# A change to a kernel

A Trainium2 kernel in Tile for eight cores. Each change is traced through the code before it is run; then its result is given, and at the end why.

## The inputs

From the reference program:

~~~python
D_MODEL = 1024
BATCH = 1
SEQ = 1024
DEPTH = 1
MEM_LEN = 256
MIX_WIDTH = D_MODEL
GDN_HEADS = 4
GDN_HEAD_DIM = 128
GDN_WIDTH = GDN_HEADS * GDN_HEAD_DIM
CFM_WIDTH = MIX_WIDTH - GDN_WIDTH
GDN_SHORT_CONV = 4
CHUNK = 64
CFM_KERNEL = 31
XATTN_HEADS = 4
XATTN_HEAD_DIM = D_MODEL // XATTN_HEADS
D_FF = 2816
FFN_CONV = 3
EPS = 1e-6
IN_COLS = 4 * GDN_WIDTH + 2 * GDN_HEADS + 2 * CFM_WIDTH
kernel_name = "hybrid_gdn_conformer_xattn_convffn"
_drawn_inputs = setup_float32
def setup_float32(seed: int = 0) -> dict:
    key = jax.random.key(0)
    ks = jax.random.split(key, 24)
    f32 = jnp.float32
    def nrm(k, shape, scale):
        return jax.random.normal(k, shape, f32) * scale
    x = nrm(ks[0], (BATCH, SEQ, D_MODEL), 1.0)
    mem = nrm(ks[1], (BATCH, MEM_LEN, D_MODEL), 1.0)
    norm_g = 1.0 + nrm(ks[2], (DEPTH, 6, D_MODEL), 0.05)
    w_in = nrm(ks[3], (DEPTH, D_MODEL, IN_COLS), D_MODEL ** -0.5)
    gdn_conv_w = nrm(ks[4], (DEPTH, GDN_SHORT_CONV, 3 * GDN_WIDTH), GDN_SHORT_CONV ** -0.5)
    gdn_a_log = jnp.log(jax.random.uniform(ks[5], (DEPTH, GDN_HEADS), f32, 1.0, 16.0))
    dt = jnp.exp(jax.random.uniform(ks[6], (DEPTH, GDN_HEADS), f32,
                                    math.log(1e-3), math.log(1e-1)))
    gdn_dt_bias = dt + jnp.log(-jnp.expm1(-dt))
    gdn_norm_g = 1.0 + nrm(ks[7], (DEPTH, GDN_HEAD_DIM), 0.05)
    cfm_dw_w = nrm(ks[8], (DEPTH, CFM_KERNEL, CFM_WIDTH), CFM_KERNEL ** -0.5)
    cfm_dw_b = nrm(ks[9], (DEPTH, CFM_WIDTH), 0.02)
    cfm_ln_g = 1.0 + nrm(ks[10], (DEPTH, CFM_WIDTH), 0.05)
    cfm_ln_b = nrm(ks[11], (DEPTH, CFM_WIDTH), 0.02)
    w_out = nrm(ks[12], (DEPTH, MIX_WIDTH, D_MODEL), MIX_WIDTH ** -0.5)
    mem_norm_g = 1.0 + nrm(ks[13], (DEPTH, D_MODEL), 0.05)
    xa_w_q = nrm(ks[14], (DEPTH, D_MODEL, D_MODEL), D_MODEL ** -0.5)
    xa_w_kv = nrm(ks[15], (DEPTH, D_MODEL, 2 * D_MODEL), D_MODEL ** -0.5)
    xa_w_o = nrm(ks[16], (DEPTH, D_MODEL, D_MODEL), D_MODEL ** -0.5)
    ffn_w_up = nrm(ks[17], (DEPTH, D_MODEL, 2 * D_FF), D_MODEL ** -0.5)
    ffn_conv_w = nrm(ks[18], (DEPTH, FFN_CONV, 2 * D_FF), FFN_CONV ** -0.5)
    ffn_conv_b = nrm(ks[19], (DEPTH, 2 * D_FF), 0.02)
    ffn_w_down = nrm(ks[20], (DEPTH, D_FF, D_MODEL), D_FF ** -0.5)
    return {"x": x, "mem": mem, "norm_g": norm_g, "w_in": w_in, "gdn_conv_w": gdn_conv_w,
            "gdn_a_log": gdn_a_log, "gdn_dt_bias": gdn_dt_bias, "gdn_norm_g": gdn_norm_g,
            "cfm_dw_w": cfm_dw_w, "cfm_dw_b": cfm_dw_b, "cfm_ln_g": cfm_ln_g, "cfm_ln_b": cfm_ln_b,
            "w_out": w_out, "mem_norm_g": mem_norm_g, "xa_w_q": xa_w_q, "xa_w_kv": xa_w_kv,
            "xa_w_o": xa_w_o, "ffn_w_up": ffn_w_up, "ffn_conv_w": ffn_conv_w,
            "ffn_conv_b": ffn_conv_b, "ffn_w_down": ffn_w_down}
def setup_float32(seed=0):
    import zlib
    import numpy as np
    out = dict(_drawn_inputs(seed))
    spreads = {}
    factors = {'cfm_ln_b': 4.841, 'ffn_conv_b': 4.067}
    for name, (base, spread) in spreads.items():
        noise = np.random.default_rng([zlib.crc32(name.encode()), seed]).standard_normal(out[name].shape)
        drawn = base * np.exp(spread * noise) if base else spread * noise
        out[name] = __import__('jax').numpy.asarray(drawn.astype(out[name].dtype))
    for name, factor in factors.items():
        out[name] = (out[name] * factor).astype(out[name].dtype)
    return out
def setup_inputs():
    return {k: jnp.asarray(v).astype(jnp.bfloat16) for k, v in setup_float32(0).items()}
~~~

## The kernel

This version passes the check below.

~~~python
import ml_dtypes
import numpy as np
import concourse.bass as bass
from concourse import mybir
AF = mybir.ActivationFunctionType
ALU = mybir.AluOpType
AX = mybir.AxisListType
BF = mybir.dt.bfloat16
F32 = mybir.dt.float32
G8 = [list(range(8))]
EPS = 1e-6
NEG = -30000.0
def input_shard_spec():
    return {}
def _const_bf():
    i = np.arange(128)
    blocks = [np.eye(128)]
    blocks.append(np.where(i[None, :] >= i[:, None], 0.0, NEG))
    for lv in range(7):
        s = 1 << lv
        same = (i[:, None] // (2 * s)) == (i[None, :] // (2 * s))
        lower = ((i[None, :] // s) % 2 == 1) & ((i[:, None] // s) % 2 == 0)
        m = (same & lower).astype(np.float64)
        blocks.append(-m if lv == 0 else m)
    return np.concatenate(blocks, axis=1).astype(ml_dtypes.bfloat16)
def _const_f32():
    i = np.arange(128)
    return np.concatenate([np.eye(128), (i[:, None] <= i[None, :]) * 1.0], axis=1).astype(np.float32)
def _const_core():
    t = np.zeros((8, 128, 2), np.float32)
    for c in range(8):
        t[c, :, 0] = 1.0 if c >= 4 else 0.0
        t[c, :, 1] = 1.0 if c >= 1 else 0.0
    return t
def kernel(tc, ins, outs):
    nc = tc.nc
    x = ins["x"][0]
    mem = ins["mem"][0]
    ng = ins["norm_g"][0]
    w_in = ins["w_in"][0].rearrange("(k p) c -> p k c", p=128)
    out = outs[0][0]
    pid_s = nc.sync.partition_id()
    hd_s = nc.sync.snap(pid_s % 4)
    hf_s = nc.sync.snap(pid_s // 4)
    pid_v = nc.vector.partition_id()
    hd_v = nc.vector.snap(pid_v % 4)
    hf_v = nc.vector.snap(pid_v // 4)
    prev_v = nc.vector.snap((pid_v + 7) % 8)
    V, S, P, T = nc.vector, nc.scalar, nc.gpsimd, nc.tensor
    D = nc.sync.dma_start
    DA = nc.scalar.dma_start
    import contextlib
    es = contextlib.ExitStack()
    with es:
        cst = es.enter_context(tc.sbuf_pool(name="cst", bufs=1))
        mid = es.enter_context(tc.sbuf_pool(name="mid", bufs=1))
        wp = es.enter_context(tc.sbuf_pool(name="wp", bufs=1))
        pP = es.enter_context(tc.psum_pool(name="pP", bufs=2))
        pC = es.enter_context(tc.psum_pool(name="pC", bufs=2))
        pN = es.enter_context(tc.psum_pool(name="pN", bufs=1))
        pS = es.enter_context(tc.psum_pool(name="pS", bufs=1))
        pF = es.enter_context(tc.psum_pool(name="pF", bufs=2))
        def mkps(pool, tag):
            def f(dt=F32):
                n = (512 if dt == F32 else 1024)
                return pool.tile([128, n], dt, name="ps" + tag, tag=tag)
            return f
        psP, psC, psN, psS, psF = mkps(pP, "P"), mkps(pC, "C"), mkps(pN, "N"), mkps(pS, "S"), mkps(pF, "F")
        s_send = mid.tile([128, 128], BF, name="s_send")
        s_recv = mid.tile([128, 8, 128], BF, name="s_recv")
        o_send = mid.tile([128, 8, 128], BF, name="o_send")
        o_recv = mid.tile([128, 8, 128], BF, name="o_recv")
        kv_send = mid.tile([128, 512], BF, name="kv_send")
        kv_all = mid.tile([128, 8, 512], BF, name="kv_all")
        hl_send = mid.tile([128, 16], BF, name="hl_send")
        hl_recv = mid.tile([128, 8, 16], BF, name="hl_recv")
        cctx = tc.collective(
            replica_groups=G8,
            shared_outs=[s_recv[:], o_recv[:], kv_all[:], hl_recv[:]],
            sems=4,
        )
        cc = cctx.__enter__()
        sem_s, sem_o, sem_kv, sem_hl = cc.sems
        cb = cst.tile([128, 9 * 128], BF, name="cb")
        cf = cst.tile([128, 256], F32, name="cf")
        cm = cst.tile([128, 2], F32, name="cm")
        cbd = nc.inline_tensor(_const_bf(), name="cbd")
        cfd = nc.inline_tensor(_const_f32(), name="cfd")
        cmd = nc.inline_tensor(_const_core(), name="cmd")
        ident = cb[:, 0:128]
        identf = cf[:, 0:128]
        Uf = cf[:, 128:256]
        dgc2 = wp.tile([128, 2, 31, 128], BF, name="dgc2", tag="C")
        w_q = wp.tile([128, 8, 1024], BF, name="w_q", tag="B")
        w_out = wp.tile([128, 8, 1024], BF, name="w_out", tag="A")
        epool = tc.sbuf_pool(name="early", bufs=1)
        ep = epool.__enter__()
        w_cfm = ep.tile([128, 8, 1024], BF, name="w_cfm")
        w_a = ep.tile([128, 8, 512], BF, name="w_a")
        w_ab = ep.tile([128, 8, 8], BF, name="w_ab")
        xt = [ep.tile([128, 1024], BF, name=f"xt{n}", tag="xt", bufs=4) for n in range(4)]
        xh = ep.tile([32, 1024], BF, name="xh")
        rows1 = ep.tile([124, 128], BF, name="rows1")
        rows2 = ep.tile([12, 128], BF, name="rows2")
        rowsg = ep.tile([8, 128], BF, name="rowsg")
        rows2b = ep.tile([37, 128], BF, name="rows2b")
        rows3 = ep.tile([88, 128], BF, name="rows3")
        rows4 = ep.tile([88, 128], BF, name="rows4")
        memt = [ep.tile([128, 1024], BF, name=f"memt{m}", tag="xt", bufs=4) for m in range(2)]
        w_kv = ep.tile([128, 8, 256], BF, name="w_kv")
        dt_b = ep.tile([128, 8], BF, name="dt_b")
        wa_v = w_in[:, :, 0:2048].rearrange("p k (b c) -> p k b c", b=4)
        wa_t = w_a[:].rearrange("p k (b c) -> p k b c", b=4)
        def load_wa(k0, k1, b0, b1):
            for b in range(b0, b1):
                D(out=wa_t[:, k0:k1, b, :], in_=wa_v[:, k0:k1, b, bass.ds(hd_s * 128, 128)])
        warm = cst.tile([128, 1], F32, name="warm")
        V.memset(warm[:], 0.0)
        DA(out=cb[:, 0:128], in_=cbd[:, 0:128])
        S.activation(warm[:], warm[:], AF.Tanh)
        D(out=xt[0][:], in_=x[bass.ds(hf_s * 512, 128), :])
        D(out=cm[:], in_=cmd[bass.ds(pid_s, 1)].rearrange("a p f -> (a p) f"))
        D(out=xh[:], in_=x[bass.ds(hf_s * 480, 32), :])
        DA(out=rowsg[:], in_=ng[0].rearrange("(a p) -> a p", p=128))
        DA(out=w_ab[:], in_=w_in[:, :, 2048:2056])
        for n in range(1, 4):
            D(out=xt[n][:], in_=x[bass.ds(hf_s * 512 + 128 * n, 128), :])
        load_wa(0, 8, 1, 2)
        load_wa(0, 8, 0, 1)
        src = ins["gdn_conv_w"][0].rearrange("t (b c) -> t b c", b=3)
        for t in range(3):
            D(out=rows2[4 * t:4 * t + 4, :], in_=src[:, t, bass.ds(hd_s * 128, 128)])
        load_wa(0, 8, 2, 3)
        D(out=dt_b[:, 0:4], in_=ins["gdn_a_log"][0:1, :].to_broadcast([128, 4]))
        D(out=dt_b[:, 4:8], in_=ins["gdn_dt_bias"][0:1, :].to_broadcast([128, 4]))
        D(out=cf[:], in_=cfd[:, :])
        D(out=cb[:, 128:], in_=cbd[:, 128:])
        D(out=rows1[:], in_=ins["cfm_dw_w"][0].rearrange("t (b p) -> (t b) p", p=128))
        for kk in range(4):
            D(out=w_cfm[:, 2 * kk:2 * kk + 2, :], in_=w_in[:, 2 * kk:2 * kk + 2, 2056:3080])
        load_wa(0, 8, 3, 4)
        D(out=rows2b[0:4, :], in_=ins["cfm_dw_b"][0].rearrange("(a p) -> a p", p=128))
        D(out=rows2b[4:8, :], in_=ins["cfm_ln_g"][0].rearrange("(a p) -> a p", p=128))
        D(out=rows2b[8:12, :], in_=ins["cfm_ln_b"][0].rearrange("(a p) -> a p", p=128))
        D(out=rows2b[12:20, :], in_=ng[2].rearrange("(a p) -> a p", p=128))
        D(out=rows2b[20:28, :], in_=ng[4].rearrange("(a p) -> a p", p=128))
        D(out=rows2b[28:36, :], in_=ins["mem_norm_g"][0].rearrange("(a p) -> a p", p=128))
        D(out=rows2b[36:37, :], in_=ins["gdn_norm_g"][0:1, :])
        for m in range(2):
            D(out=memt[m][:], in_=mem[m * 128:(m + 1) * 128, :])
        wkv = ins["xa_w_kv"][0].rearrange("(k p) c -> p k c", p=128)
        D(out=w_kv[:, :, 0:128], in_=wkv[:, :, bass.ds(pid_s * 128, 128)])
        D(out=w_kv[:, :, 128:256], in_=wkv[:, :, bass.ds(pid_s * 128 + 1024, 128)])
        xres = mid.tile([128, 1024], BF, name="xres")
        g1b = mid.tile([128, 1024], BF, name="g1b")
        g3b = mid.tile([128, 1024], BF, name="g3b")
        g5b = mid.tile([128, 1024], BF, name="g5b")
        fcw = ins["ffn_conv_w"][0].rearrange("t (b p) -> (t b) p", p=128)
        wo_v = ins["w_out"][0].rearrange("(k p) c -> p k c", p=128)
        wq_v = ins["xa_w_q"][0].rearrange("(k p) c -> p k c", p=128)
        wxo_v = ins["xa_w_o"][0].rearrange("(k p) c -> p k c", p=128)
        for kk in (2, 3, 0, 1):
            D(out=w_out[:, 2 * kk:2 * kk + 2, :], in_=wo_v[:, 2 * kk:2 * kk + 2, :])
        D(out=xres[:], in_=x[bass.ds(pid_s * 128, 128), :])
        D(out=g1b[:], in_=ng[1:2, :].to_broadcast([128, 1024]))
        for kk in range(4):
            D(out=w_q[:, 2 * kk:2 * kk + 2, :], in_=wq_v[:, 2 * kk:2 * kk + 2, :])
        D(out=g3b[:], in_=ng[3:4, :].to_broadcast([128, 1024]))
        D(out=g5b[:], in_=ng[5:6, :].to_broadcast([128, 1024]))
        D(out=rows3[:], in_=fcw[0:88, :])
        D(out=rows4[0:44, :], in_=fcw[88:132, :])
        D(out=rows4[44:88, :], in_=ins["ffn_conv_b"][0].rearrange("(a p) -> a p", p=128))
        ones_b = cst.tile([128, 128], BF, name="ones_b")
        P.memset(ones_b[:], 1.0)
        ones_f = cst.tile([128, 128], F32, name="ones_f")
        P.memset(ones_f[:], 1.0)
        mhalf = cst.tile([128, 8], F32, name="mhalf")
        P.memset(mhalf[:], -0.5)
        P.memset(o_send[:], 0.0)
        cnt = [0]
        last_pow = [None]
        def rstd(ss, n, inv, pool, parts=128, eps=EPS):
            cnt[0] += 1
            t = pool.tile([128, n], F32, name=f"rs{cnt[0]}")
            V.tensor_scalar(t[:parts], ss, inv, eps, ALU.mult, ALU.add)
            r = pool.tile([128, n], F32, name=f"rr{cnt[0]}")
            last_pow[0] = P.tensor_tensor(r[:parts], t[:parts], mhalf[:parts, 0:n], ALU.pow)
            return r
        def prstd(ss, pool, parts=128):
            cnt[0] += 1
            r = pool.tile([128, 1], F32, name=f"rp{cnt[0]}")
            V.tensor_scalar_add(r[:parts], ss, EPS)
            r2 = pool.tile([128, 1], F32, name=f"rq{cnt[0]}")
            P.tensor_tensor(r2[:parts], r[:parts], mhalf[:parts, 0:1], ALU.pow)
            return r2
        def to_cols(rows, nrow, name, pool, psn):
            p = psn(BF)
            n = nrow
            T.transpose(p[:, 0:nrow], rows[0:nrow, :], cb[0:nrow, 0:nrow])
            t = pool.tile([128, n], F32, name=name)
            V.tensor_copy(t[:], p[:, 0:nrow])
            return t
        g0 = cst.tile([128, 8], F32, name="g0")
        xT = ep.tile([128, 8, 544], BF, name="xT")
        junk = ep.tile([128, 1024], BF, name="junk")
        ssx = ep.tile([128, 8], F32, name="ssx")
        def diag(dst, col, n, w):
            src_ = col if n is None else col[:, :, None].to_broadcast([128, n, w])
            pat = [[-1, w]] if n is None else [[0, n], [-1, w]]
            return P.affine_select(dst, src_, pattern=pat, compare_op=ALU.is_equal, fill=0.0, base=0, channel_multiplier=1)
        def norm_T(src, parts, col, dst_lo, mask=None, dve_sq=False):
            if dve_sq:
                V.scalar_tensor_tensor(junk[:parts], src, 1.0 / 1024, src, ALU.mult, ALU.mult, accum_out=ssx[:parts, col:col + 1])
            else:
                S.activation(junk[:parts], src, AF.Square, scale=1.0 / 32, accum_out=ssx[:parts, col:col + 1])
            r = prstd(ssx[:parts, col:col + 1], ep, parts)
            if mask is not None:
                P.tensor_tensor(r[:parts], r[:parts], mask, ALU.mult)
            dr = ep.tile([128, 128], BF, name="drx", tag="drx", bufs=2)
            P.affine_select(dr[:parts, :parts], r[:parts, 0:1].to_broadcast([parts, parts]), pattern=[[-1, parts]],
                            compare_op=ALU.is_equal, fill=0.0, base=0, channel_multiplier=1)
            for hv in range(2):
                p = (psP, psC)[hv]()
                pv = p[:].rearrange("p (k t) -> p k t", k=4)
                for k in range(4):
                    T.matmul(pv[:, k, 0:parts], src[:, (4 * hv + k) * 128:(4 * hv + k + 1) * 128], dr[:parts, :parts], start=True, stop=True)
                nd = 4 if hv == 0 else 2
                V.tensor_tensor(xT[:, 4 * hv:4 * hv + nd, dst_lo:dst_lo + parts], pv[:, 0:nd, 0:parts],
                                g0[:, 4 * hv:4 * hv + nd, None].to_broadcast([128, nd, parts]), ALU.mult)
                for k in range(nd, 4):
                    S.activation(xT[:, 4 * hv + k, dst_lo:dst_lo + parts], pv[:, k, 0:parts], AF.Copy, scale=g0[:, 4 * hv + k:4 * hv + k + 1])
        p0 = psS(BF)
        T.transpose(p0[:, 0:8], rowsg[0:8, :], cb[0:8, 0:8])
        V.tensor_copy(g0[:], p0[:, 0:8])
        norm_T(xh[:], 32, 7, 0, mask=cm[0:32, 0:1], dve_sq=True)
        norm_T(xt[0][:], 128, 0, 32)
        norm_T(xt[1][:], 128, 1, 160)
        norm_T(xt[2][:], 128, 2, 288)
        norm_T(xt[3][:], 128, 3, 416)
        pr2 = to_cols(rows2, 12, "pr2", ep, psS)
        V.tensor_scalar_mul(pr2[:], pr2[:], 0.5)
        dgq = ep.tile([128, 12, 128], BF, name="dgq")
        diag(dgq[:], pr2, 12, 128)
        zT = ep.tile([128, 3, 516], BF, name="zT")
        qkvT = ep.tile([128, 3, 4, 128], BF, name="qkvT")
        p = psC()
        for b in range(3):
            for k in range(8):
                T.matmul(p[:, 4 * b:4 * b + 3], w_a[:, k, b * 128:(b + 1) * 128], xT[:, k, 29:32], start=(k == 0), stop=(k == 7))
        V.tensor_copy(zT[:, :, 0:3], p[:, 0:12].rearrange("p (b t) -> p b t", b=3)[:, :, 0:3])
        dww = to_cols(rows1, 124, "dww", ep, psN)
        dwwb = ep.tile([128, 31, 4], BF, name="dwwb")
        V.tensor_scalar_mul(dwwb[:], dww[:].rearrange("p (t b) -> p t b", b=4), 0.5)
        pab = psS()
        pabv = pab[:, 0:32].rearrange("p (n c) -> p n c", n=4)
        for n in range(4):
            for k in range(8):
                T.matmul(pabv[:, n, :], xT[:, k, 32 + 128 * n:160 + 128 * n], w_ab[:, k, :], start=(k == 0), stop=(k == 7))
        zab = ep.tile([128, 4, 8], F32, name="zab")
        V.tensor_copy(zab[:], pabv)
        zz = ep.tile([128, 2, 4], F32, name="zz")
        V.tensor_scalar(zz[:, 0], zab[:, :, bass.ds(hd_v, 1)].rearrange("p n o -> p (n o)"),
                        dt_b[:, bass.ds(hd_v + 4, 1)], None, ALU.add)
        V.tensor_copy(zz[:, 1], zab[:, :, bass.ds(hd_v + 4, 1)].rearrange("p n o -> p (n o)"))
        sc = ep.tile([128, 2, 4], F32, name="sc")
        V.scalar_tensor_tensor(sc[:], zz[:], -1.0, zz[:], ALU.mult, ALU.min)
        ee = ep.tile([128, 2, 4], F32, name="ee")
        S.activation(ee[:], sc[:], AF.Exp)
        na = ep.tile([128, 4], F32, name="na")
        S.activation(na[:], dt_b[:, 0:4], AF.Exp)
        ll = ep.tile([128, 2, 4], F32, name="ll")
        S.activation(ll[:], ee[:], AF.Ln, bias=ones_f[:, 0:1])
        gneg = ep.tile([128, 4], F32, name="gneg")
        lnb = ep.tile([128, 4], F32, name="lnb")
        V.scalar_tensor_tensor(gneg[:], zz[:, 0], 0.0, ll[:, 0], ALU.max, ALU.add)
        V.scalar_tensor_tensor(lnb[:], zz[:, 1], 0.0, ll[:, 1], ALU.min, ALU.subtract)
        V.tensor_scalar(gneg[:], gneg[:], na[:, bass.ds(hd_v, 1)], -1.0, ALU.mult, ALU.mult)
        pgc = psS()
        T.matmul(pgc[:, 0:4], Uf, gneg[:], start=True, stop=True)
        T.matmul(pgc[:, 4:8], ones_f[:], gneg[:], start=True, stop=True)
        gcl = ep.tile([128, 2, 4], F32, name="gcl")
        V.tensor_copy(gcl[:], pgc[:, 0:8].rearrange("p (a n) -> p a n", a=2))
        vx = ep.tile([128, 5, 4], F32, name="vx")
        ngc = ep.tile([128, 4], F32, name="ngc")
        V.tensor_scalar_mul(ngc[:], gcl[:, 0], -1.0)
        V.tensor_add(vx[:, 0], gcl[:, 0], lnb[:])
        V.tensor_sub(vx[:, 1], gcl[:, 1], gcl[:, 0])
        V.tensor_copy(vx[:, 2], lnb[:])
        V.tensor_copy(vx[:, 3], gcl[:, 1])
        V.tensor_scalar_add(vx[:, 4], gcl[:, 0], float(np.log(128.0 ** -0.5)))
        fx = ep.tile([128, 5, 4], F32, name="fx")
        S.activation(fx[:], vx[:], AF.Exp)
        def expmat(rowv, name):
            dg = ep.tile([128, 4, 128], F32, name="dg" + name, tag="dg", bufs=1)
            diag(dg[:], rowv, 4, 128)
            pe = psS()
            pev = pe[:].rearrange("p (n t) -> p n t", n=4)
            T.matmul(pe[:], ident, cb[:, None, 128:256].to_broadcast([128, 4, 128]), start=True, stop=False)
            T.matmul(pe[:], ones_f[:], dg[:].rearrange("p n t -> p (n t)"), start=False, stop=True)
            e = ep.tile([128, 4, 128], BF, name="e" + name)
            for n in range(4):
                S.activation(e[:, n, :], pev[:, n, :], AF.Exp, bias=ngc[:, n:n + 1])
            return e
        e1 = expmat(vx[:, 0], "1")
        def evac(i, dst, srcv):
            (S.copy if i % 2 == 0 else V.tensor_copy)(dst, srcv)
        def proj(n):
            c0 = 32 + 128 * n
            p = psP()
            pv = p[:, 0:384].rearrange("p (b t) -> p b t", b=3)
            for b in (1, 0, 2):
                for k in range(8):
                    T.matmul(pv[:, b, :], w_a[:, k, b * 128:(b + 1) * 128], xT[:, k, c0:c0 + 128], start=(k == 0), stop=(k == 7))
            evac(0, zT[:, :, 3 + 128 * n:131 + 128 * n], pv)
        def conv(n):
            p2 = psC()
            pv2 = p2[:, 0:384].rearrange("p (b t) -> p b t", b=3)
            for b in range(3):
                for t in range(4):
                    T.matmul(pv2[:, b, :], dgq[:, 4 * b + t, :], zT[:, b, 128 * n + t:128 * n + t + 128], start=(t == 0), stop=(t == 3))
            th = ep.tile([128, 3, 128], BF, name="thq", tag="thq", bufs=2)
            S.activation(th[:], pv2, AF.Tanh)
            qk = qkvT[:, 0:2, n, :]
            V.scalar_tensor_tensor(qkvT[:, :, n, :], th[:], 1.0, pv2, ALU.add, ALU.mult)
            sq = ep.tile([128, 2, 128], BF, name="sq", tag="sq", bufs=2)
            V.tensor_mul(sq[:], qk, qk)
            pn = (psN, psS)[n % 2]()
            for b in range(2):
                T.matmul(pn[:, b:b + 1], sq[:, b, :], ones_b[:, 0:1], start=True, stop=True)
            r = rstd(pn[:, 0:2], 2, 1.0, ep)
            dr = ep.tile([128, 2, 128], BF, name="dr", tag="dr", bufs=2)
            last_pow[0] = diag(dr[:], r, 2, 128)
            T.matmul(pn[:, 0:256], ones_b[:], dr[:].rearrange("p b t -> p (b t)"), start=True, stop=True)
            V.tensor_tensor(qk, qk, pn[:, 0:256].rearrange("p (b t) -> p b t", b=2), ALU.mult)
        drm = []
        for m in range(2):
            S.activation(junk[:], memt[m][:], AF.Square, scale=1.0 / 32, accum_out=ssx[:, 4 + m:5 + m])
            r = prstd(ssx[:, 4 + m:5 + m], ep)
            dr = ep.tile([128, 128], BF, name=f"drm{m}")
            diag(dr[:], r[:, 0:1].to_broadcast([128, 128]), None, 128)
            drm.append(dr)
        for n in range(4):
            proj(n)
            conv(n)
        l2_pow = last_pow[0]
        e2 = expmat(vx[:, 4], "2")
        qT, kT, vT = qkvT[:, 0], qkvT[:, 1], qkvT[:, 2]
        KV = ep.tile([128, 4, 256], BF, name="KV")
        kd = ep.tile([128, 4, 128], BF, name="kd")
        qf = ep.tile([128, 4, 128], BF, name="qf")
        AT = ep.tile([128, 4, 128], BF, name="AT")
        wu = ep.tile([128, 4, 256], BF, name="wu")
        def msk(lv):
            return cb[:, None, 256 + lv * 128:384 + lv * 128].to_broadcast([128, 2, 128])
        idb2 = cb[:, None, 0:128].to_broadcast([128, 2, 128])
        BT = [[None] * 7, [None] * 7]
        Nm, Mm = [None, None], [None, None]
        def v2(p):
            return p[:, 0:256].rearrange("p (n t) -> p n t", n=2)
        def l_part(hh):
            sl = slice(2 * hh, 2 * hh + 2)
            pk = (psP, psC)[hh]()
            for n in range(2):
                T.matmul(pk[:, n * 128:(n + 1) * 128], kT[:, 2 * hh + n, :], kT[:, 2 * hh + n, :], start=True, stop=True)
            LT = ep.tile([128, 2, 128], BF, name=f"LT{hh}")
            V.tensor_tensor(LT[:], v2(pk), e1[:, sl, :], ALU.mult)
            nm = ep.tile([128, 2, 128], BF, name="Nm", tag=f"Nm{hh}", bufs=2)
            V.tensor_tensor(nm[:], LT[:], msk(0), ALU.mult)
            V.tensor_tensor(nm[:], nm[:], idb2, ALU.add)
            for lv in range(1, 7):
                BT[hh][lv] = ep.tile([128, 2, 128], BF, name=f"BT{hh}{lv}", tag=f"BT{hh}", bufs=5)
                V.tensor_tensor(BT[hh][lv][:], LT[:], msk(lv), ALU.mult)
            pm = (psP, psC)[hh](BF)
            mm = ep.tile([128, 2, 128], BF, name="Mm", tag=f"Mm{hh}", bufs=2)
            for n in range(2):
                T.transpose(pm[:, n * 128:(n + 1) * 128], nm[:, n, :], ident)
            S.copy(mm[:], pm[:, 0:256].rearrange("p (n t) -> p n t", n=2))
            Nm[hh], Mm[hh] = nm, mm
        dgc = []
        for b in range(4):
            dgb = ep.tile([128, 31, 128], BF, name=f"dgc{b}") if b < 2 else dgc2[:, b - 2]
            with tc.issue_after(l2_pow.ins):
                for t0, t1 in ((0, 8), (8, 16), (16, 24), (24, 31)):
                    P.affine_select(dgb[:, t0:t1, :], dwwb[:, t0:t1, b:b + 1].to_broadcast([128, t1 - t0, 128]),
                                    pattern=[[0, t1 - t0], [-1, 128]], compare_op=ALU.is_equal, fill=0.0, base=0, channel_multiplier=1)
            dgc.append(dgb)
        l_part(0)
        l_part(1)
        pr = to_cols(rows2b, 37, "pr", cst, psS)
        dwb, lng, lnbi = pr[:, 0:4], pr[:, 4:8], pr[:, 8:12]
        g2, g4, gm, gng = pr[:, 12:20], pr[:, 20:28], pr[:, 28:36], pr[:, 36:37]
        V.tensor_scalar_mul(pr[:, 4:12], pr[:, 4:12], 0.5)
        V.tensor_scalar_mul(pr[:, 36:37], pr[:, 36:37], 0.5)
        for lv in range(1, 7):
            last = lv == 6
            X = [None, None]
            for hh in range(2):
                px = (psP, psC)[hh]()
                for n in range(2):
                    T.matmul(px[:, n * 128:(n + 1) * 128], BT[hh][lv][:, n, :], Mm[hh][:, n, :], start=True, stop=True)
                X[hh] = ep.tile([128, 2, 128], BF, name="X", tag=f"X{hh}", bufs=2)
                S.mul(X[hh][:], v2(px), -1.0)
            for hh in range(2):
                pn = (psP, psC)[hh]()
                if not last:
                    for n in range(2):
                        T.matmul(pn[:, 256 + n * 128:384 + n * 128], Nm[hh][:, n, :], X[hh][:, n, :], start=True, stop=False)
                        T.matmul(pn[:, 256 + n * 128:384 + n * 128], ident, Mm[hh][:, n, :], start=False, stop=True)
                for n in range(2):
                    T.matmul(pn[:, n * 128:(n + 1) * 128], X[hh][:, n, :], Nm[hh][:, n, :], start=True, stop=True)
                N2 = ep.tile([128, 2, 128], BF, name="Nm", tag=f"Nm{hh}", bufs=2)
                if not last:
                    M2 = ep.tile([128, 2, 128], BF, name="Mm", tag=f"Mm{hh}", bufs=2)
                    mv = pn[:, 256:512].rearrange("p (n t) -> p n t", n=2)
                    evac(hh, M2[:], mv)
                    Mm[hh] = M2
                V.tensor_tensor(N2[:], Nm[hh][:], v2(pn), ALU.add)
                Nm[hh] = N2
        def fb(i):
            return fx[:, i, :, None].to_broadcast([128, 4, 128])
        def tok(src):
            p = psN(BF)
            for n in range(4):
                T.transpose(p[:, n * 128:(n + 1) * 128], src[:, n, :], ident)
            return p[:, 0:512].rearrange("p (n t) -> p n t", n=4)
        pkt = tok(kT)
        V.tensor_tensor(KV[:, :, 0:128], pkt, fb(0), ALU.mult)
        V.tensor_tensor(kd[:], pkt, fb(1), ALU.mult)
        V.tensor_tensor(KV[:, :, 128:256], tok(vT), fb(2), ALU.mult)
        V.tensor_tensor(qf[:], tok(qT), fb(4), ALU.mult)
        for hh in range(2):
            pq = psN()
            for n in range(2):
                T.matmul(pq[:, n * 128:(n + 1) * 128], kT[:, 2 * hh + n, :], qT[:, 2 * hh + n, :], start=True, stop=True)
            V.tensor_tensor(AT[:, 2 * hh:2 * hh + 2, :], v2(pq), e2[:, 2 * hh:2 * hh + 2, :], ALU.mult)
        PT = ep.tile([128, 4, 128], BF, name="PT")
        for hh in range(2):
            pw = (psP, psC)[hh]()
            pwv = pw[:].rearrange("p (n t) -> p n t", n=2)
            for n in range(2):
                T.matmul(pwv[:, n, :], Nm[hh][:, n, :], KV[:, 2 * hh + n, :], start=True, stop=True)
            S.mul(wu[:, 2 * hh:2 * hh + 2, 0:128], pwv[:, :, 0:128], -1.0)
            V.tensor_copy(wu[:, 2 * hh:2 * hh + 2, 128:256], pwv[:, :, 128:256])
            pp = psN()
            ppv = v2(pp)
            for n in range(2 * hh, 2 * hh + 2):
                T.matmul(ppv[:, n - 2 * hh, :], wu[:, n, 0:128], kd[:, n, :], start=True, stop=True)
                V.scalar_tensor_tensor(PT[:, n, :], ident, fx[:, 3, n:n + 1], ppv[:, n - 2 * hh, :], ALU.mult, ALU.add)
        SG = [None] * 5
        for n in range(4):
            pc = psS()
            T.matmul(pc[:, 0:128], kd[:, n, :], wu[:, n, 128:256], start=True, stop=(n == 0))
            if n > 0:
                T.matmul(pc[:, 0:128], PT[:, n, :], SG[n][:, 0:128], start=False, stop=True)
            if n < 3:
                SG[n + 1] = ep.tile([128, 256], BF, name=f"SG{n + 1}")
                V.tensor_copy(SG[n + 1][:, 0:128], pc[:, 0:128])
                T.matmul(pc[:, 128:256], PT[:, n, :], SG[n][:, 128:256] if n > 0 else ident, start=True, stop=True)
                S.copy(SG[n + 1][:, 128:256], pc[:, 128:256])
            else:
                V.tensor_copy(s_send[:], pc[:, 0:128])
        inc = cc.remote_dma_broadcast_einops(s_recv[:], s_send[:], remote_sem=sem_s, repeat="R p f -> S p R f")
        cc.wait_inc(sem_s, inc, acquire=[s_recv[:]], expected_ns=2000)
        pqt = psP()
        pqtv = pqt[:].rearrange("p (n t) -> p n t", n=4)
        for n in range(4):
            T.matmul(pqtv[:, n, :], qf[:, n, :], ident, start=True, stop=False)
            T.matmul(pqtv[:, n, :], wu[:, n, 0:128], AT[:, n, :], start=False, stop=True)
        QT = ep.tile([128, 4, 128], BF, name="QT")
        S.copy(QT[:], pqtv)
        pqg = psP()
        pqgv = pqg[:].rearrange("p (n t) -> p n t", n=4)
        for n in range(1, 4):
            T.matmul(pqgv[:, n, :], SG[n][:, 128:256], QT[:, n, :], start=True, stop=True)
        QG = ep.tile([128, 4, 128], BF, name="QG")
        S.copy(QG[:, 1:4, :], pqgv[:, 1:4, :])
        zg = ep.tile([128, 4, 128], BF, name="zg")
        for n in range(4):
            pgt = psF()
            for k in range(8):
                T.matmul(pgt[:, 0:128], xT[:, k, 32 + 128 * n:160 + 128 * n], w_a[:, k, 384:512], start=(k == 0), stop=(k == 7))
            tg = ep.tile([128, 128], BF, name="tg", tag="tg", bufs=4)
            S.activation(tg[:], pgt[:, 0:128], AF.Tanh, scale=0.5)
            zr = ep.tile([128, 128], BF, name="zr", tag="zr", bufs=4)
            S.copy(zr[:], pgt[:, 0:128])
            V.scalar_tensor_tensor(zg[:, n, :], tg[:], 1.0, zr[:], ALU.add, ALU.mult)
        s_in = ep.tile([128, 128], BF, name="s_in")
        s_in_i = V.tensor_scalar_mul(s_in[:], s_recv[:, bass.ds(hd_v, 1), :].rearrange("p o f -> p (o f)"), cm[:, 0:1])
        po = psP()
        pov = po[:].rearrange("p (n t) -> p n t", n=4)
        for n in range(4):
            T.matmul(pov[:, n, :], AT[:, n, :], wu[:, n, 128:256], start=True, stop=False)
            if n > 0:
                T.matmul(pov[:, n, :], QT[:, n, :], SG[n][:, 0:128], start=False, stop=False)
            po_i = T.matmul(pov[:, n, :], (QT if n == 0 else QG)[:, n, :], s_in[:], start=False, stop=True)
        sso = ep.tile([128, 4], F32, name="sso")
        og = ep.tile([128, 4, 128], BF, name="og")
        jko = ep.tile([128, 128], BF, name="jko")
        for n in range(4):
            S.activation(jko[:], pov[:, n, :], AF.Square, accum_out=sso[:, n:n + 1])
        V.tensor_tensor(og[:], pov, zg[:], ALU.mult)
        ro = rstd(sso[:], 4, 1.0 / 128, ep)
        V.tensor_tensor(o_send[:, bass.ds(hf_v * 4, 4), :], og[:], ro[:, :, None].to_broadcast([128, 4, 128]), ALU.mult)
        inc = cc.remote_dma_broadcast_einops(o_recv[:], o_send[:], remote_sem=sem_o, rearrange="R p S f -> S p R f")
        cc.wait_inc(sem_o, inc, acquire=[o_recv[:]], expected_ns=2000)
        xl = ep.tile([128, 8, 160], BF, name="xl", tag="dgq")
        V.tensor_copy(xl[:], xT[:, :, bass.ds(hd_v * 128, 160)])
        cg = ep.tile([128, 4, 160], BF, name="cg")
        for b in range(4):
            pa = psF()
            for half in (1, 0):
                col = half * 512 + b * 128
                for k in range(8):
                    T.matmul(pa[:, half * 160:half * 160 + 160], w_cfm[:, k, col:col + 128], xl[:, k, :], start=(k == 0), stop=(k == 7))
            th = ep.tile([128, 160], BF, name="th", tag="th", bufs=2)
            S.activation(th[:], pa[:, 160:320], AF.Tanh, scale=0.5)
            ca = ep.tile([128, 160], BF, name="ca", tag="ca", bufs=2)
            S.copy(ca[:], pa[:, 0:160])
            V.scalar_tensor_tensor(cg[:, b, :], th[:], 1.0, ca[:], ALU.add, ALU.mult)
        cv = ep.tile([128, 4, 128], BF, name="cv", tag="e1")
        for b in range(4):
            pcv = psF()
            with tc.issue_after(po_i.ins) if b >= 2 else contextlib.nullcontext():
                for t in range(31):
                    T.matmul(pcv[:, 0:128], dgc[b][:, t, :], cg[:, b, 2 + t:130 + t], start=(t == 0), stop=(t == 30))
            S.activation(cv[:, b, :], pcv[:, 0:128], AF.Identity, bias=dwb[:, b:b + 1])
        with tc.issue_after(s_in_i.ins):
            pmu = psF()
            for b in range(4):
                T.matmul(pmu[:, 0:128], ones_b[:], cv[:, b, :], start=(b == 0), stop=(b == 3))
            xc = ep.tile([128, 4, 128], F32, name="xc", tag="dg", bufs=1)
            V.scalar_tensor_tensor(xc[:], pmu[:, None, 0:128].to_broadcast([128, 4, 128]), -1.0 / 512, cv[:], ALU.mult, ALU.add)
            xs = ep.tile([128, 4, 128], BF, name="xs", tag="e2")
            S.activation(xs[:], xc[:], AF.Square)
            pvr = psF()
            for b in range(4):
                T.matmul(pvr[:, 128:129], xs[:, b, :], ones_b[:, 0:1], start=(b == 0), stop=(b == 3))
            rl = rstd(pvr[:, 128:129], 1, 1.0 / 512, ep)
            dl = ep.tile([128, 128], F32, name="dl")
            V.tensor_scalar_mul(dl[:], identf, rl[:, 0:1])
            T.matmul(pvr[:, 0:128], ones_f[:], dl[:], start=True, stop=True)
            V.tensor_tensor(xc[:], xc[:], pvr[:, None, 0:128].to_broadcast([128, 4, 128]), ALU.mult)
            cT = mid.tile([128, 4, 128], BF, name="cT")
            vc = ep.tile([128, 4, 128], BF, name="vc")
            tcf = ep.tile([128, 4, 128], BF, name="tcf")
            for b in range(4):
                V.tensor_scalar(vc[:, b, :], xc[:, b, :], lng[:, b:b + 1], lnbi[:, b:b + 1], ALU.mult, ALU.add)
            for b in range(4):
                S.activation(tcf[:, b, :], xc[:, b, :], AF.Tanh, scale=lng[:, b:b + 1], bias=lnbi[:, b:b + 1])
            V.scalar_tensor_tensor(cT[:], tcf[:], 1.0, vc[:], ALU.add, ALU.mult)
        ssr = cst.tile([128, 1], F32, name="ssr")
        S.activation(junk[:], xres[:], AF.Square, scale=1.0 / 32, accum_out=ssr[:, 0:1])
        V.tensor_scalar_add(ssr[:], ssr[:], EPS)
        mT = ep.tile([128, 8, 256], BF, name="mT", tag="zT")
        for m in range(2):
            dr = drm[m]
            for hv in range(2):
                p = psF()
                pv = p[:].rearrange("p (k t) -> p k t", k=4)
                for k in range(4):
                    T.matmul(pv[:, k, :], memt[m][:, (4 * hv + k) * 128:(4 * hv + k + 1) * 128], dr[:], start=True, stop=True)
                if hv == 0:
                    V.tensor_tensor(mT[:, 0:4, m * 128:(m + 1) * 128], pv, gm[:, 0:4, None].to_broadcast([128, 4, 128]), ALU.mult)
                else:
                    for k in range(4):
                        S.activation(mT[:, 4 + k, m * 128:(m + 1) * 128], pv[:, k, :], AF.Copy, scale=gm[:, 4 + k:5 + k])
        pkk = psF()
        for k in range(8):
            T.matmul(pkk[:, 0:256], w_kv[:, k, 0:128], mT[:, k, :], start=(k == 0), stop=(k == 7))
        for m in range(2):
            for k in range(8):
                T.matmul(pkk[:, 256 + m * 128:384 + m * 128], mT[:, k, m * 128:(m + 1) * 128], w_kv[:, k, 128:256], start=(k == 0), stop=(k == 7))
        S.copy(kv_send[:], pkk[:])
        inc = cc.remote_dma_broadcast_einops(kv_all[:], kv_send[:], remote_sem=sem_kv, repeat="R p f -> S p R f")
        cc.wait_inc(sem_kv, inc, acquire=[kv_all[:]])
        f3 = to_cols(rows3, 88, "f3", cst, psS)
        f4 = to_cols(rows4, 88, "f4", cst, psS)
        por = psN(BF)
        porv = por[:, 0:512].rearrange("p (n t) -> p n t", n=4)
        orv = ep.tile([128, 4, 128], BF, name="orv")
        V.tensor_copy(orv[:], o_recv[:, bass.ds(hf_v * 4, 4), :])
        for n in range(4):
            T.transpose(porv[:, n, :], orv[:, n, :], ident)
        oT = mid.tile([128, 4, 128], BF, name="oT")
        V.tensor_scalar_mul(oT[:], porv, gng[:, 0:1])
        y = [psC(), psC()]
        for j in range(2):
            for b in range(4):
                T.matmul(y[j][:], oT[:, b, :], w_out[:, b, j * 512:(j + 1) * 512], start=(b == 0), stop=False)
        for j in range(2):
            for b in range(4):
                T.matmul(y[j][:], cT[:, b, :], w_out[:, 4 + b, j * 512:(j + 1) * 512], start=False, stop=(b == 3))
        w_o = wp.tile([128, 8, 1024], BF, name="w_o", tag="C")
        for kk in range(4):
            D(out=w_o[:, 2 * kk:2 * kk + 2, :], in_=wxo_v[:, 2 * kk:2 * kk + 2, :])
        epool.__exit__(None, None, None)
        lpool = es.enter_context(tc.sbuf_pool(name="late", bufs=1, reuse_waits="tile"))
        wup_v = ins["ffn_w_up"][0].rearrange("(k p) c -> p k c", p=128)
        wdn_v = ins["ffn_w_down"][0].rearrange("(k p) c -> p k c", p=128)
        w_up_t = [lpool.tile([128, 8, 2, 256], BF, name=f"wu{i}") for i in range(8)]
        w_down_t = [lpool.tile([128, 2, 1024], BF, name=f"wd{i}") for i in range(9)]
        mp = es.enter_context(tc.sbuf_pool(name="mp", bufs=1))
        def load_ffn(i):
            for j in range(2):
                D(out=w_up_t[i][:, :, j, :], in_=wup_v[:, :, j * 2816 + i * 256:j * 2816 + (i + 1) * 256])
            D(out=w_down_t[i][:] if i < 9 else w_down_t[i], in_=wdn_v[:, 2 * i:2 * i + 2, :])
        def gate(i, src_):
            for sl in (w_up_t[i][:, 0, 0, 0:1], w_up_t[i][:, 0, 1, 0:1], w_down_t[i][:, 0, 0:1]):
                P.tensor_copy(sl, src_)
        for i in range(4):
            gate(i, oT[:, 0, 0:1])
            load_ffn(i)
        jk2 = mid.tile([128, 512], BF, name="jk2")
        jk3 = mid.tile([128, 512], BF, name="jk3")
        def gain_part(yb, gb, hin=None):
            cnt[0] += 1
            c0 = mp.tile([128, 2], F32, name=f"c0{cnt[0]}")
            cs = mp.tile([128, 2, 2], F32, name=f"cs{cnt[0]}")
            yg = []
            for j in range(2):
                sl = slice(j * 512, (j + 1) * 512)
                t = mp.tile([128, 512], F32, name="pt", tag="pt", bufs=2)
                S.activation(jk2[:], yb[j][:], AF.Square, scale=1.0 / 32, accum_out=c0[:, j:j + 1])
                V.tensor_tensor(t[:], yb[j][:], gb[:, sl], ALU.mult)
                if hin is not None:
                    S.activation(jk2[:], t[:], AF.Square, scale=1.0 / 32, accum_out=cs[:, j, 0:1])
                    V.scalar_tensor_tensor(jk3[:], t[:], 2.0 / 1024, hin[:, sl], ALU.mult, ALU.mult, accum_out=cs[:, j, 1:2])
                yg.append(t)
            t = mp.tile([128, 1], F32, name=f"ct{cnt[0]}")
            V.tensor_scalar(t[:], c0[:, 0:1], c0[:, 1:2], EPS, ALU.add, ALU.add)
            r = mp.tile([128, 1], F32, name=f"cr{cnt[0]}")
            P.tensor_tensor(r[:], t[:], mhalf[:, 0:1], ALU.pow)
            return yg, r, cs
        def resid(yb, gb, hin, ssin, gcol, hout, dstT):
            yg, r, cs = gain_part(yb, gb, hin)
            n_ = cnt[0]
            cc2 = mp.tile([128, 2], F32, name=f"cq{n_}")
            V.tensor_add(cc2[:], cs[:, 0], cs[:, 1])
            v_ = mp.tile([128, 1], F32, name=f"cv{n_}")
            V.scalar_tensor_tensor(v_[:], cc2[:, 0:1], r[:, 0:1], cc2[:, 1:2], ALU.mult, ALU.add)
            so = mp.tile([128, 1], F32, name=f"so{n_}")
            V.scalar_tensor_tensor(so[:], v_[:], r[:, 0:1], ssin, ALU.mult, ALU.add)
            r2 = mp.tile([128, 1], F32, name=f"c2{n_}")
            P.tensor_tensor(r2[:], so[:], mhalf[:, 0:1], ALU.pow)
            d2 = mp.tile([128, 128], BF, name=f"d2{n_}")
            diag(d2[:], r2[:, 0:1].to_broadcast([128, 128]), None, 128)
            for j in range(2):
                sl = slice(j * 512, (j + 1) * 512)
                V.scalar_tensor_tensor(hout[:, sl], yg[j][:], r[:, 0:1], hin[:, sl], ALU.mult, ALU.add)
            for j in range(2):
                p = psF()
                pv = p[:].rearrange("p (k t) -> p k t", k=4)
                for k in range(4):
                    T.matmul(pv[:, k, :], hout[:, j * 512 + k * 128:j * 512 + (k + 1) * 128], d2[:], start=True, stop=True)
                ka = 0 if j == 0 else 2
                V.tensor_tensor(dstT[:, 4 * j + ka:4 * j + 4, :], pv[:, ka:4, :], gcol[:, 4 * j + ka:4 * j + 4, None].to_broadcast([128, 4 - ka, 128]), ALU.mult)
                for k in range(ka):
                    S.activation(dstT[:, 4 * j + k, :], pv[:, k, :], AF.Copy, scale=gcol[:, 4 * j + k:4 * j + k + 1])
            return so
        hT = mp.tile([128, 8, 128], BF, name="hT")
        h1 = mp.tile([128, 1024], BF, name="h1", tag="h1", bufs=1)
        h2 = mp.tile([128, 1024], BF, name="h2")
        so1 = resid(y, g1b, xres, ssr[:, 0:1], g2, h1, hT[:])
        for i in range(4, 7):
            gate(i, hT[:, 0, 0:1])
            load_ffn(i)
        qhT = mp.tile([128, 8, 128], BF, name="qhT")
        oaT = mp.tile([128, 8, 128], BF, name="oaT")
        mx = mp.tile([128, 4], F32, name="mx")
        sm = mp.tile([128, 4], F32, name="sm")
        pnn = []
        for g in range(2):
            p = psP()
            pv = p[:].rearrange("p (c t) -> p c t", c=4)
            for c in range(4):
                for k in range(8):
                    T.matmul(pv[:, c, :], w_q[:, k, (4 * g + c) * 128:(4 * g + c + 1) * 128], hT[:, k, :], start=(k == 0), stop=(k == 7))
            S.copy(qhT[:, 4 * g:4 * g + 2, :], pv[:, 0:2, :])
            V.tensor_copy(qhT[:, 4 * g + 2:4 * g + 4, :], pv[:, 2:4, :])
            psc = psF()
            scv = psc[:].rearrange("p (h m) -> p h m", h=2)
            for h2_ in range(2):
                for c in range(2):
                    T.matmul(scv[:, h2_, :], qhT[:, 4 * g + 2 * h2_ + c, :], kv_all[:, 4 * g + 2 * h2_ + c, 0:256], start=(c == 0), stop=(c == 1))
            gs = slice(2 * g, 2 * g + 2)
            V.reduce_max(mx[:, gs], scv, AX.X)
            V.tensor_scalar_mul(mx[:, gs], mx[:, gs], -1.0 / 16)
            pe_ = mp.tile([128, 2, 256], BF, name=f"pe{g}")
            for h2_ in range(2):
                hh = 2 * g + h2_
                S.activation(pe_[:, h2_, :], scv[:, h2_, :], AF.Exp, bias=mx[:, hh:hh + 1], scale=1.0 / 16, accum_out=sm[:, hh:hh + 1])
            V.reciprocal(sm[:, gs], sm[:, gs])
            pnn.append(pe_)
        for g in range(2):
            pt = (psN, psS)[g](BF)
            pn_ = mp.tile([128, 2, 256], BF, name=f"pn{g}")
            for h2_ in range(2):
                V.tensor_scalar_mul(pn_[:, h2_, :], pnn[g][:, h2_, :], sm[:, 2 * g + h2_:2 * g + h2_ + 1])
                for m in range(2):
                    T.transpose(pt[:, (2 * h2_ + m) * 128:(2 * h2_ + m + 1) * 128], pn_[:, h2_, m * 128:(m + 1) * 128], ident)
            pT = mp.tile([128, 4, 128], BF, name=f"pT{g}")
            evac(g + 1, pT[:], pt[:, 0:512].rearrange("p (m t) -> p m t", m=4))
            pov2 = psP()
            for h2_ in range(2):
                for c in range(2):
                    for m in range(2):
                        T.matmul(pov2[:, (2 * h2_ + c) * 128:(2 * h2_ + c + 1) * 128],
                                 kv_all[:, 4 * g + 2 * h2_ + c, 256 + m * 128:384 + m * 128], pT[:, 2 * h2_ + m, :], start=(m == 0), stop=(m == 1))
            pov2v = pov2[:].rearrange("p (c t) -> p c t", c=4)
            S.copy(oaT[:, 4 * g:4 * g + 2, :], pov2v[:, 0:2, :])
            V.tensor_copy(oaT[:, 4 * g + 2:4 * g + 4, :], pov2v[:, 2:4, :])
        wA = wp.tile([128, 8, 2, 512], BF, name="wA", tag="A")
        wB = wp.tile([128, 8192], BF, name="wB", tag="B")
        w_up_t += [wA[:, :, :, 0:256], wA[:, :, :, 256:512],
                   wB[:, 0:4096].rearrange("p (k j c) -> p k j c", k=8, j=2)]
        w_down_t += [wB[:, 4096:6144].rearrange("p (a c) -> p a c", a=2),
                     wB[:, 6144:8192].rearrange("p (a c) -> p a c", a=2)]
        y = [psC(), psC()]
        for j in range(2):
            for k in range(8):
                T.matmul(y[j][:], oaT[:, k, :], w_o[:, k, j * 512:(j + 1) * 512], start=(k == 0), stop=(k == 7))
        fT = mp.tile([128, 8, 130], BF, name="fT")
        resid(y, g3b, h1, so1[:, 0:1], g4, h2, fT[:, :, 2:130])
        V.tensor_copy(hl_send[:].rearrange("p (k t) -> p k t", t=2), fT[:, :, 128:130])
        inc = cc.remote_dma_broadcast_einops(hl_recv[:], hl_send[:], remote_sem=sem_hl, repeat="R p f -> S p R f")
        cc.wait_inc(sem_hl, inc, acquire=[hl_recv[:]], expected_ns=2000)
        V.tensor_scalar_mul(fT[:, :, 0:2], hl_recv[:, bass.ds(prev_v, 1), :].rearrange("p o (k t) -> p (o k) t", t=2), cm[:, 1:2])
        for i in range(7, 11):
            gate(i, fT[:, 0, 0:1])
            load_ffn(i)
        yf = [psC(), psC()]
        def fcol(t, blk):
            idx = t * 44 + blk
            return f3[:, idx:idx + 1] if idx < 88 else f4[:, idx - 88:idx - 87]
        for i in range(22):
            wt = w_up_t[i // 2]
            cs = (i % 2) * 128
            p = (psP, psF, psS, psP, psF)[i % 5]()
            pv = p[:, 0:260].rearrange("p (j t) -> p j t", j=2)
            for j in range(2):
                for k in range(8):
                    T.matmul(pv[:, j, :], wt[:, k, j, cs:cs + 128], fT[:, k, :], start=(k == 0), stop=(k == 7))
            u = []
            for j in range(2):
                blk = i + 22 * j
                t0 = mp.tile([128, 128], F32, name=f"t0{j}", tag=f"t0{j}", bufs=2)
                S.activation(t0[:], pv[:, j, 2:130], AF.Identity, scale=fcol(2, blk), bias=f4[:, 44 + blk:45 + blk])
                V.scalar_tensor_tensor(t0[:], pv[:, j, 1:129], fcol(1, blk), t0[:], ALU.mult, ALU.add)
                V.scalar_tensor_tensor(t0[:], pv[:, j, 0:128], fcol(0, blk), t0[:], ALU.mult, ALU.add)
                u.append(t0)
            sa = mp.tile([128, 128], F32, name="sa", tag="sa", bufs=2)
            S.activation(sa[:], u[0][:], AF.Silu)
            gt = mp.tile([128, 128], BF, name="gt", tag="gt", bufs=3)
            P.tensor_tensor(gt[:], sa[:], u[1][:], ALU.mult)
            for j in range(2):
                T.matmul(yf[j][:], gt[:], w_down_t[i // 2][:, i % 2, j * 512:(j + 1) * 512], start=(i == 0), stop=(i == 21))
        ob = mp.tile([128, 1024], BF, name="ob", tag="h1", bufs=1)
        yg, r5, _ = gain_part(yf, g5b)
        for j in range(2):
            sl = slice(j * 512, (j + 1) * 512)
            V.scalar_tensor_tensor(ob[:, sl], yg[j][:], r5[:, 0:1], h2[:, sl], ALU.mult, ALU.add)
        cctx.__exit__(None, None, None)
        fin = wp.tile([128, 8, 1024], BF, name="fin", tag="C")
        with tc.collective(replica_groups=G8, shared_outs=[fin[:]], sems=1) as c2:
            inc = c2.remote_dma_broadcast_einops(fin[:], ob[:], remote_sem=c2.sems[0], repeat="R p f -> S p R f")
            c2.wait_inc(c2.sems[0], inc, acquire=[fin[:]])
        D(out=out.rearrange("(r p) c -> p r c", p=128), in_=fin[:])
~~~

## The check

Each version is built for the chip and then run in the instruction-level simulator with its race detector on. The run must end, and the outputs must be finite and agree with the reference within bounds. A version can fail by a data race, a semaphore race, a deadlock, NaN or inf, wrong values, a read of memory that it has not written, or a refusal by the build. The simulator fills memory that was never written with NaN and refuses most reads of bytes that still belong to an earlier tile. Tile gives a tile its slot at its first write; tiles of one tag take their slots in the order in which the code first writes them, while other ready work may be reordered; a deadlock over slots is found when the kernel is built.

## Change 1, to the kernel above

~~~diff
--- before.py
+++ after.py
@@ -2,6 +2,7 @@
 import numpy as np
 import concourse.bass as bass
 from concourse import mybir
+from concourse.libnrt import PhysicalAddress, get_dma_mask_from_physical, logical_to_physical_core_id
 AF = mybir.ActivationFunctionType
 ALU = mybir.AluOpType
 AX = mybir.AxisListType
@@ -151,7 +152,7 @@
         wkv = ins["xa_w_kv"][0].rearrange("(k p) c -> p k c", p=128)
         D(out=w_kv[:, :, 0:128], in_=wkv[:, :, bass.ds(pid_s * 128, 128)])
         D(out=w_kv[:, :, 128:256], in_=wkv[:, :, bass.ds(pid_s * 128 + 1024, 128)])
-        xres = mid.tile([128, 1024], BF, name="xres")
+        xres = mid.tile([128, 1024], BF, name="xres", tag="xres")
         g1b = mid.tile([128, 1024], BF, name="g1b")
         g3b = mid.tile([128, 1024], BF, name="g3b")
         g5b = mid.tile([128, 1024], BF, name="g5b")
@@ -659,7 +660,7 @@
             return so
         hT = mp.tile([128, 8, 128], BF, name="hT")
         h1 = mp.tile([128, 1024], BF, name="h1", tag="h1", bufs=1)
-        h2 = mp.tile([128, 1024], BF, name="h2")
+        h2 = mid.tile([128, 1024], BF, name="h2", tag="xres")
         so1 = resid(y, g1b, xres, ssr[:, 0:1], g2, h1, hT[:])
         for i in range(4, 7):
             gate(i, hT[:, 0, 0:1])
@@ -728,6 +729,12 @@
         for i in range(7, 11):
             gate(i, fT[:, 0, 0:1])
             load_ffn(i)
+        cctx.__exit__(None, None, None)
+        fin = wp.tile([128, 8, 1024], BF, name="fin", tag="C")
+        for q in range(8):
+            V.memset(fin[:, q, :], 0.0)
+        c2ctx = tc.collective(replica_groups=G8, shared_outs=[fin[:]], sems=2)
+        c2 = c2ctx.__enter__()
         yf = [psC(), psC()]
         def fcol(t, blk):
             idx = t * 44 + blk
@@ -743,14 +750,14 @@
             u = []
             for j in range(2):
                 blk = i + 22 * j
-                t0 = mp.tile([128, 128], F32, name=f"t0{j}", tag=f"t0{j}", bufs=2)
+                t0 = mp.tile([128, 128], F32, name=f"t0{j}", tag=f"t0{j}", bufs=3)
                 S.activation(t0[:], pv[:, j, 2:130], AF.Identity, scale=fcol(2, blk), bias=f4[:, 44 + blk:45 + blk])
                 V.scalar_tensor_tensor(t0[:], pv[:, j, 1:129], fcol(1, blk), t0[:], ALU.mult, ALU.add)
                 V.scalar_tensor_tensor(t0[:], pv[:, j, 0:128], fcol(0, blk), t0[:], ALU.mult, ALU.add)
                 u.append(t0)
             sa = mp.tile([128, 128], F32, name="sa", tag="sa", bufs=2)
             S.activation(sa[:], u[0][:], AF.Silu)
-            gt = mp.tile([128, 128], BF, name="gt", tag="gt", bufs=3)
+            gt = mp.tile([128, 128], BF, name="gt", tag="gt", bufs=4)
             P.tensor_tensor(gt[:], sa[:], u[1][:], ALU.mult)
             for j in range(2):
                 T.matmul(yf[j][:], gt[:], w_down_t[i // 2][:, i % 2, j * 512:(j + 1) * 512], start=(i == 0), stop=(i == 21))
@@ -759,9 +766,23 @@
         for j in range(2):
             sl = slice(j * 512, (j + 1) * 512)
             V.scalar_tensor_tensor(ob[:, sl], yg[j][:], r5[:, 0:1], h2[:, sl], ALU.mult, ALU.add)
-        cctx.__exit__(None, None, None)
-        fin = wp.tile([128, 8, 1024], BF, name="fin", tag="C")
-        with tc.collective(replica_groups=G8, shared_outs=[fin[:]], sems=1) as c2:
-            inc = c2.remote_dma_broadcast_einops(fin[:], ob[:], remote_sem=c2.sems[0], repeat="R p f -> S p R f")
-            c2.wait_inc(c2.sems[0], inc, acquire=[fin[:]])
-        D(out=out.rearrange("(r p) c -> p r c", p=128), in_=fin[:])
+        for arm in tc.SwitchCoreId([mybir.EngineType.Pool]):
+            r = arm.logical % 8
+            me = logical_to_physical_core_id(arm.logical, arm.node_id_4, trn_type="TRN2")
+            root = logical_to_physical_core_id(arm.logical - r, arm.node_id_4, trn_type="TRN2")
+            pa = PhysicalAddress.from_phys(root, node_id=arm.node_id_4)
+            for j in range(2):
+                sl = slice(j * 512, (j + 1) * 512)
+                c2.remote_dma(fin[:, r, sl], ob[:, sl], remote_sem=c2.sems[j], pid=pa.pnc, routing_id=pa.rid,
+                              dma_engine_mask=get_dma_mask_from_physical(me, root))
+            for j in range(2):
+                if r == 0:
+                    tot = 0
+                    for q in range(8):
+                        pq = logical_to_physical_core_id(arm.logical + q, arm.node_id_4, trn_type="TRN2")
+                        tot += bin(get_dma_mask_from_physical(pq, root)).count("1")
+                    c2.wait_inc(c2.sems[j], tot, acquire=[fin[:, :, j * 512:(j + 1) * 512]])
+        for j in range(2):
+            sl = slice(j * 512, (j + 1) * 512)
+            D(out=out.rearrange("(r p) c -> p r c", p=128)[:, :, sl], in_=fin[:, :, sl])
+        c2ctx.__exit__(None, None, None)
~~~

### Trace

1. Hunks in order.
 - Import of `PhysicalAddress`, `get_dma_mask_from_physical` and `logical_to_physical_core_id`.
 - `xres` gets tag "xres" in `mid` (bufs=1), and `h2` moves from `mp` to `mid` under that tag.
 - After the last `load_ffn`: `cctx` is left earlier, `fin` (wp, tag "C") is taken and zeroed in eight VectorE memsets, and a second collective opens with two semaphores.
 - `t0{j}` goes from 2 to 3 buffers, `gt` from 3 to 4.
 - The closing broadcast of `ob` becomes a per-core switch on Pool. Each core sends two halves to the root's `fin[:, r, sl]`, and only the root waits. Two output DMAs follow, then the collective exit.

2. The `xres`/`h2` slot. Both are [128, 1024] BF, 2048 bytes. Readers of `xres` are `S.activation(junk[:], xres[:], ...)` and the first `resid(y, g1b, xres, ...)`, in `gain_part` and in `hout = yg*r + hin`. The first write of `h2` is in the second `resid(y, g3b, h1, ..., h2, ...)`, as `hout`. Could it need the slot before the readers are done? Its input `y` comes from `w_o` times `oaT`, which comes from `hT`, made from `h1`, which is made from `xres`. Outside that chain are the Square of `xres`, whose `ssr` feeds `ssin` of the first `resid`, and the read in `gain_part`, whose `cs` feeds `so`; both go into `so`, hence `r2`, `d2` and `hT`. All old reads precede the new write by data, and Tile's release adds the wait. There is no cycle, since no reader of `xres` needs `h2`. `h2` is read last in the `ob` line and nothing takes the tag after it.

3. Space. `mp` loses 2048 bytes (`h2`) and gains 2 x 512 for `t0` plus 256 for `gt`, net -768 bytes per partition. `mid` does not grow. Tag "C" already held `w_o` and `fin` at 16384 bytes.

4. Deeper rotation. `t0` j=0: trips i=0, 1, 2 take slots 0, 1, 2; i=3 reuses slot 0 after the Silu of trip 0; i=21 takes slot 0 again. `gt`: i=4 waits for trip 0's two matmuls. Each reuse waits on an earlier trip only, so no wait cycle forms.

5. Early exit of `cctx`. Users of its shared tiles: `s_recv` in `s_in`, `o_recv` in `orv`, `kv_all` in the attention loops, `hl_recv` in `V.tensor_scalar_mul(fT[:, :, 0:2], hl_recv...)`. All are written before the exit line. The four waits on `sem_s`, `sem_o`, `sem_kv`, `sem_hl` are also before it. Nothing in the FFN loop uses `cc`. The removed block held the old single-semaphore wait; the new waits on `c2.sems[j]` stand for it.

6. `fin` taken before the FFN loop. The previous owner of "C" is `w_o`, read by the second `y` matmuls. `fT` depends on those, and the eight memsets name the tile first, so Tile makes them wait for these matmuls. `ob` and the FFN weights use other slots: `w_up_t[8..10]` and `w_down_t[9..10]` are in tags "A" and "B". Each memset is 1024 BF elements into SBUF, legal on VectorE.

7. Can a peer's data land in the root's `fin` before the root's zeros? The collective is opened with `shared_outs=[fin[:]]` after the memsets in code order, so a readiness signal for `fin` would depend on its writers. The old code had no earlier write of `fin`, but the tile there had also to wait for `w_o` to be released before peers could write. The ready handshake must cover that same case. Whether `remote_dma` waits as the broadcast does is inside the library and not printed; the first core sends only after 22 FFN trips, long after the memsets.

8. Addresses. For core 5: r = 5, root logical = 0, destination `fin[:, 5, sl]`, 128 x 512 BF from `ob[:, sl]`. For core 0: r = 0, self-send to `fin[:, 0, sl]`. The eight destinations are disjoint in the second dimension and the two halves disjoint in the third. Together they cover all of `fin` on the root, so every zero is replaced there.

9. Semaphore counts. On the root each `sems[j]` gets eight transfers. The wait is `tot`, the sum over q = 0..7 of the bits of the mask from core q to the root. The Trainium skill's DMA page says that the participating engines each post a +1 after their data. With a mask of b engines the natural count is b, and the sends use the same mask function, `get_dma_mask_from_physical(me, root)`. Could half 1's increments meet half 0's wait? Each half has its own semaphore, and each wait asks for the full total, so no partial count passes. Whether a masked remote DMA adds b or another number is not printed.

10. Output read. The waits name `acquire=[fin[:, :, j*512:(j+1)*512]]` inside the Pool switch, and `D(... in_=fin[:, :, sl])` follows. Tile orders the sync read behind that acquire. The collective exits after both reads are written. On cores 1 to 7 no wait runs; `fin` there receives nothing, since all targets are the root, so their reads see only the zeros of the memsets: defined bytes, no race, no NaN.

11. Values on other cores. Cores 1 to 7 store zeros to `out`, where the old code stored the full result on every core. Is that wrong? If all eight copies are compared, the version fails with finite wrong values. If the result is taken from core 0 it is complete: rows r*128 to r*128+127 from `fin[:, r, :]`. The check's text does not say which copy is read. The memset of all eight rows has a use only on cores whose `fin` is never filled, so the design keeps those outputs finite and relies on the root's copy. The printed lines do not settle this.

12. Deadlock around the switch. Sends come before waits on every core, in both halves. The root's Pool waits for peers that never wait for the root's result. `ob` comes from VectorE and needs Pool only for `r5`, issued earlier. No cycle is visible.

13. Weighing. Slots, space, early exit, counts and reads hold on the printed lines. The riskiest new access is the remote write into the zeroed `fin` on the root, closed by the collective opened on `shared_outs=[fin[:]]` after the memsets and by the wait on `tot`. The main open risk is the zeros in seven cores' outputs, which would give wrong values; after it, the library's count for masked sends. A pass is forecast, with wrong values as the likeliest failure.

Verdict before the run: it passes the check (chance of passing: 69 in 100).

### Result

The version passed the check.

## Why change 1 passed

A near version read memory that it had not written, or went out of bounds:

~~~text
concourse.bass_interp.WorkerFailure: Worker process crashed during simulation: 2 (exit code 1), 6 (exit code 1), 7 (exit code 1)
Worker 2 raised RuntimeError: Attempt to read data for sbuf tensor fin_1837 (id: 277) accessed memory that's potentially conflicting with
- w_o_1490 (line 594, id: 219)
(The other workers' errors are in this exception's `raised`, and on stderr.)
~~~

From that version to this one:

~~~diff
--- before.py
+++ after.py
@@ -732,4 +732,6 @@
         cctx.__exit__(None, None, None)
         fin = wp.tile([128, 8, 1024], BF, name="fin", tag="C")
+        for q in range(8):
+            V.memset(fin[:, q, :], 0.0)
         c2ctx = tc.collective(replica_groups=G8, shared_outs=[fin[:]], sems=2)
         c2 = c2ctx.__enter__()
~~~

The change sends every core's `ob` to the root alone, yet each core still runs `D(out=out.rearrange("(r p) c -> p r c", p=128)[:, :, sl], in_=fin[:, :, sl])`. On seven cores nothing remote fills `fin`. Its slot, tag "C", last held `w_o`.

The line that keeps this right is `V.memset(fin[:, q, :], 0.0)` for q = 0 to 7. It covers all 8 x 1024 columns, so every core's `fin` owns its bytes before the output reads.

The near version lacks only those two lines. Its message says worker 2, a non-root core, read `fin_1837` while the bytes conflicted with `w_o_1490`; workers 6 and 7 crashed too. The message does not name the reading instruction, but the output DMAs are the only local reads of `fin` in the code. The deciding rule, that bytes of an earlier tile may not be read, comes from the check's text and the message.

On the root, `c2.wait_inc(...)` executes nothing itself; it makes later accesses to the acquired half of `fin` wait. The arm announces `tot`, and the DMA after the join waits for it. The other cores announce none and are padded. Their zeros reached no failing comparison.

On a chip. No chip run of this version is shown, and a pass in the simulator leaves that open.

The trace in hindsight. Step 10 decided it: on cores 1 to 7 the reads "see only the zeros of the memsets: defined bytes".

Step 1's "only the root waits", step 10's "On cores 1 to 7 no wait runs" and step 12's "The root's Pool waits for peers" are false: the call runs no Pool wait, and the output DMA after the join waits for the largest announced count, which the join pads on the other cores. Step 12's claim that `ob` "needs Pool only for `r5`" misses `gt`, which Pool makes and which feeds `yf` and so `ob`; it too is issued earlier, so no cycle follows.

Steps 7 and 9 rested on left-out library lines, the send handshake and the count per masked send. Step 11 left open which copy is compared. The pass settles these for the check only.

To carry over. When a broadcast to all cores becomes a send to one root, check that every core which receives nothing but still reads the destination tile has written all of it locally, above all when its slot belonged to an earlier tile.
